# A change to a kernel

A Trainium2 kernel in raw Bass. Each change is traced through the code before it is run; then its result is given, and at the end why.

## The inputs

From the reference program:

~~~python
D_MODEL = 1024
BATCH = 1
SEQ = 512
DEPTH = 2
DEC_BATCH = 8
DEC_SEQ = 1
PAST_LEN = 1024
PAGE_SIZE = 128
N_MIXERS = 2
N_GLA_LAYERS = (DEPTH + 1) // 2
N_NSA_LAYERS = DEPTH // 2
D_FF = 4 * D_MODEL
EPS = 1e-6
GLA_HEADS = 4
GLA_DK_TOT = D_MODEL // 2
GLA_DV_TOT = D_MODEL
GLA_DK = GLA_DK_TOT // GLA_HEADS
GLA_DV = GLA_DV_TOT // GLA_HEADS
GLA_GATE_RANK = 16
GLA_TAU = 16.0
GLA_CHUNK = 64
GLA_IN = 2 * GLA_DK_TOT + 2 * GLA_DV_TOT + GLA_GATE_RANK
NSA_HEADS = 16
NSA_KV_HEADS = 4
NSA_GROUP = NSA_HEADS // NSA_KV_HEADS
HEAD_DIM = D_MODEL // NSA_HEADS
NSA_QD = NSA_HEADS * HEAD_DIM
NSA_KVD = NSA_KV_HEADS * HEAD_DIM
NSA_IN = NSA_QD + 6 * NSA_KVD + 3 * NSA_HEADS
L_CMP = 32
CMP_STRIDE = 16
CMP_HIDDEN = 4 * HEAD_DIM
L_SLC = 64
SLC_RATIO = L_SLC // CMP_STRIDE
N_SEL = 16
WINDOW = 512
NSA_QBLOCK = 64
ROT_DIM = HEAD_DIM // 4
ROPE_THETA = 500000.0
kernel_name = 'gla_nsa_hybrid_step'
~~~

The reference program's inputs, by name, type and shape:

~~~text
x_prompt: float32 [1, 512, 1024]
x_sample: float32 [8, 1, 1024]
state_gla: float32 [1, 8, 4, 128, 256]
cache_k_cmp: float32 [1, 80, 128, 4, 64]
cache_v_cmp: float32 [1, 80, 128, 4, 64]
cache_k_slc: float32 [1, 80, 128, 4, 64]
cache_v_slc: float32 [1, 80, 128, 4, 64]
cache_k_win: float32 [1, 8, 512, 4, 64]
cache_v_win: float32 [1, 8, 512, 4, 64]
page_table: int32 [8, 8]
norm_mix: float32 [2, 1024]
norm_mlp: float32 [2, 1024]
mlp_up: float32 [2, 1024, 4096]
mlp_down: float32 [2, 4096, 1024]
gla_w_in: float32 [1, 1024, 3088]
gla_w_gate2: float32 [1, 16, 512]
gla_b_gate: float32 [1, 512]
gla_g_out: float32 [1, 256]
gla_w_out: float32 [1, 1024, 1024]
nsa_w_in: float32 [1, 1024, 2608]
nsa_b_gate: float32 [1, 48]
nsa_g_q: float32 [1, 64]
nsa_g_k: float32 [1, 3, 64]
nsa_g_kcmp: float32 [1, 64]
nsa_cmp_pe: float32 [1, 2, 32, 64]
nsa_cmp_w1: float32 [1, 2, 32, 64, 256]
nsa_cmp_b1: float32 [1, 2, 256]
nsa_cmp_w2: float32 [1, 2, 256, 64]
nsa_w_out: float32 [1, 1024, 1024]
~~~

## The kernel

This version passes the check below. Parts that the changes do not touch are left out, as marked.

~~~python
import numpy as np
import concourse.bass as bass
from concourse import mybir
from contextlib import ExitStack
F32 = mybir.dt.float32
F32R = mybir.dt.float32r
BF16 = mybir.dt.bfloat16
I32 = mybir.dt.int32
ALU = mybir.AluOpType
ACT = mybir.ActivationFunctionType
AX = mybir.AxisListType
D = 1024
NP = 512
NS = 8
T = NP + NS
HT = T // 2
DC = D // 128
FF = 4 * D
FC = FF // 128
TT = NP // 128
EPS = 1e-6
NEG = -1e30
GH, DK, DV = 4, 128, 256
TAU = 16.0
RANK = 16
# ... lines 26 to 32 left out
CS = 16
NB = PAST // CS - 1
NBP = NP // CS - 1
# ... lines 36 to 42 left out
KOFF = [TT * SUB * (s * (s + 1) // 2) for s in range(NSUB + 1)]
TILE_GLA_IN, TILE_GLA_OUT, TILE_FF0, TILE_NSA_IN, TILE_NSA_OUT, TILE_FF1, N_TILES = 0, 6, 8, 24, 29, 31, 47
PANELS = 4
BLOCKS = 2 * DC
CONSTS = {}
def _constant_columns():
    at = 0
# ... lines 50 to 57 left out
def _parameter_columns():
    at = 0
# ... lines 60 to 65 left out
def trunk(nc, ins, outs):
    ctx = ExitStack()
    with ctx:
# ... lines 69 to 77 left out
        at = {}
# ... lines 79 to 91 left out
        ring = carve("ring", 2 * 4096).rearrange("p (s c n) -> p s c n", s=2, c=8)
# ... lines 93 to 103 left out
        def P(name):
            a, n = PARAMS[name]
            return param[:, a:a + n]
        def part(name, start, *shape):
            return nc.alloc_sbuf_tensor_at(name, [128, *shape], F32R, offset=mem_base + 4 * start)
# ... lines 109 to 125 left out
        gr = carve("gr", DC * T).rearrange("p (c t) -> p c t", t=T)
        gv = carve("gv", 5 * D).rearrange("p (t n) -> p t n", n=D)
        assert used[0] == phase + 15520
        go = carve("go", DC * T).rearrange("p (c t) -> p c t", t=T)
        qe2 = carve("qe", 2 * NP).rearrange("p (s t) -> p s t", s=2)
        qp2 = carve("qp", 2 * NP).rearrange("p (s t) -> p s t", s=2)
        kd2 = carve("kd", 2 * NP).rearrange("p (s t) -> p s t", s=2)
        kp2 = carve("kp", 2 * KOFF[-1]).rearrange("p (s t) -> p s t", s=2)
        grank = carve("grank", T)[0:RANK, :]
        gw2 = carve("gw2", GH * DK)[0:RANK, :]
        wgr = carve("wgr", DC * RANK).rearrange("p (c n) -> p c n", n=RANK)
        sel = carve("sel", NS * 128)[0:NS, :].rearrange("b (s p) -> b s p", s=NS)
        elast = carve("elast", 2 * TT).rearrange("p (s c) -> p s c", s=2)
        edec = carve("edec", GH * NS).rearrange("p (h b) -> p h b", h=GH)
        logs = cols("kp", 0, GH * T).rearrange("p (h t) -> p h t", t=T)
        osq = carve("osq", 2 * NP).rearrange("p (v t) -> p v t", v=2)
        s0 = ring.rearrange("p s c n -> p (s c n)").rearrange("p (b h v) -> p b h v", b=NS, h=GH)
        gh_part = [part("gh_high", at["go"][0], DC, T), part("gh_rest", at["hT"][0], DC, T)]
        gw_high2 = part("gw_high", at["gr"][0], 2, DC, 256)
# ... lines 145 to 150 stand in the diff
        xin = cols("gr", 0, 4096).rearrange("p (t n) -> p t n", n=D)
        xins = cols("gv", 0, D)[0:NS, :]
        yout = cols("gq", 0, 4 * D).rearrange("p (t n) -> p t n", n=D)
        youts = cols("gv", 0, D)[0:NS, :]
        used[0] = phase
        nq = carve("nq", DC * T).rearrange("p (c t) -> p c t", t=T)
        nk = carve("nk", 4 * T).rearrange("p (c t) -> p c t", t=T)
        kvt = carve("kvt", 5 * 12 * 128).rearrange("p (t n) -> p t n", t=5)
        gates = carve("gates", 5 * 48).rearrange("p (t n) -> p t n", t=5)
# ... lines 160 to 166 left out
        assert used[0] <= phase + 15520
# ... lines 168 to 219 left out
        def sem(name):
            return ctx.enter_context(nc.semaphore(name))
        full = [sem(f"full{s}") for s in range(4)]
        free = [sem(f"free{s}") for s in range(4)]
        tile_in = [sem(f"tile_in{s}") for s in range(2)]
        tile_used = [sem(f"tile_used{s}") for s in range(2)]
# ... lines 226 to 231 left out
        x_ready = sem("x_ready")
        sq_ready = sem("sq_ready")
        sum_ready = sem("sum_ready")
        h_ready = sem("h_ready")
        gx_ready = sem("gx_ready")
        h_high_ready, h_rest_ready = sem("h_high_ready"), sem("h_rest_ready")
# ... lines 238 to 243 stand in the diff
        pw_high_ready, pw_rest_ready = sem("pw_high_ready"), sem("pw_rest_ready")
        u_high_ready, u_rest_ready = sem("u_high_ready"), sem("u_rest_ready")
        scale_ready = sem("scale_ready")
        dve_chain, act_chain, pool_chain = sem("dve_chain"), sem("act_chain"), sem("pool_chain")
        gz_ready = sem("gz_ready")
        gv_ready = sem("gv_ready")
# ... lines 250 to 269 left out
        ogd_ready = sem("ogd_ready")
        qe_ready = sem("qe_ready")
        osq_ready = sem("osq_ready")
        on_ready = sem("on_ready")
        og_ready = sem("og_ready")
# ... lines 275 to 286 left out
        gate_biased = sem("gate_biased")
# ... lines 288 to 337 left out
        def product(name, s):
            assert name not in turn
            turn[name] = (s, count[s])
            count[s] += 1
# ... lines 342 to 365 left out
        for what, n in GLA_STEPS:
            if what in ("kt", "at", "u", "o", "om", "vb"):
                product((what, n), {"at": 3, "u": 0, "o": 1}.get(what, 2))
        product("omd", 3)
        for n in range(DC):
            product(("gout", n), n % 2)
        def mlp_products(layer):
            product(("ms", 2 * layer + 1), 2)
            looped(("ff", layer), BLOCKS, [0, 1, 2, 3], PANELS)
        mlp_products(0)
        chunks = [("kv", j) for j in range(12)] + [("q", c) for c in range(DC)]
        is_roped = [kind == "q" or j in ROPED for kind, j in chunks]
        turned = [sum(is_roped[:n]) for n in range(len(chunks) + 1)]
        def steps():
# ... lines 380 to 396 stand in the diff
                    yield what, r, 0
            for r in range(10):
                for sp in range(8):
                    yield "x", r, sp
                    if r or sp:
                        yield ("m", r, sp - 1) if sp else ("m", r - 1, 7)
                    if (r % 5, sp) == (1, 0):
                        yield "pb", r // 5, 0
                    if r and sp in (1, 3, 5):
                        yield from tail({1: "g", 3: "c", 5: "cn"}[sp], r - 1)
            yield "m", 9, 7
            for what in ("g", "c"):
                yield what, 9, 0
        for what, r, sp in compression_steps():
            if what == "pb":
                product(("pb", r), 2)
            elif what == "x":
                product(("xt2", r, sp), 2 + sp % 2)
# ... lines 415 to 435 left out
        for what, n in attention_steps():
# ... lines 437 to 453 left out
        def where(name, i=None, n=0):
            if i is None:
                return turn[name]
            slots, base, per = turn[name]
            s = n % len(slots)
            return slots[s], i * per + (base[s] + n // len(slots))
        def claim(eng, name, i=None, n=0):
            s, k = where(name, i, n)
            if not isinstance(k, int) or k > 0:
                eng.wait_ge(free[s], k)
            return slot[s], full[s]
        def await_product(eng, name, i=None, n=0):
            s, k = where(name, i, n)
            eng.wait_ge(full[s], k + 1)
            return slot[s], free[s]
        def tok(ps):
# ... lines 470 to 492 left out
        def _(sp):
# ... lines 494 to 511 left out
            sp.dma_start(sel.rearrange("b s p -> b (s p)"), ins["sel"]).then_inc(gla_small_in, 16)
# ... lines 513 to 516 left out
            for g in range(2):
                sp.wait_ge(tile_used[g], TILE_GLA_OUT // 2)
# ... lines 519 to 547 left out
            for kv in range(2):
                if kv == 0:
                    sp.wait_ge(tile_used[1], (TILE_NSA_OUT - 1) // 2)
# ... lines 551 to 555 left out
            sp.dma_start(gate_rows[:, :], gates[0:NS, TT, :]).then_inc(gates_saved, 16)
# ... lines 557 to 563 left out
            def win_load(cache, m, wait):
# ... lines 565 to 573 left out
        def _(pool):
            chain = [0]
            def link(ins_):
                chain[0] += 1
                ins_.then_inc(pool_chain, 1)
                pool.wait_ge(pool_chain, chain[0])
            nc.gpsimd.memset(eps_col, EPS).then_inc(bf_ready, 1)
            nc.gpsimd.memset(cols("zerosb", 0, 256), 0.0).then_inc(bf_ready, 1)
            def decay_keys(h):
                pool.wait_ge(dif_exp, h + 1)
                pool.wait_ge(gz_ready, 2 * GH)
                for s in range(NSUB):
                    w = SUB * (s + 1)
                    part = kp2[:, h % 2, KOFF[s]:KOFF[s + 1]].rearrange("p (c j) -> p c j", c=TT)
                    keys = gk[:, h, 0:NP].rearrange("p (c j) -> p c j", c=TT)[:, :, 0:w]
                    last = nc.gpsimd.tensor_tensor(part, part, keys, ALU.mult)
                last.then_inc(kp_ready, 1)
            def gla_weights_rest(n):
                t, columns, high = gla_weights(n)
                pool.wait_ge(gw_high_ready, n + 1)
                high = high if t < 4 else high[:, :, :]
                nc.gpsimd.tensor_tensor(gw_rest2[:, t % 2, :, columns], ring[:, t % 2, :, columns], high.bitcast(F32),
                                        ALU.subtract).then_inc(gw_rest_ready, 1)
            pool.wait_ge(wgr_high_ready, 1)
            nc.gpsimd.tensor_tensor(wgr_part[1][:, :, :], wgr, wgr_part[0][:, :, :].bitcast(F32), ALU.subtract)\
                .then_inc(wgr_rest_ready, 1)
            gla_weights_rest(0)
            for c in range(DC // 2):
                pool.wait_ge(gh_high_ready, c + 1)
                nc.gpsimd.tensor_tensor(gh_part[1][:, c, :], hT[:, c, :], gh_part[0][:, c, :].bitcast(F32),
                                        ALU.subtract).then_inc(gh_rest_ready[0], 1)
            for n in range(1, 6 * 4):
# ... lines 606 to 611 stand in the diff
                elif what == "st":
# ... lines 613 to 626 stand in the diff
            def rows_load(r):
                kv, g = r // 5, r % 5
                if g < 4:
                    gather(rows16[r % 2], "k_cmp" if kv == 0 else "v_cmp", g, rows_in[r % 2])
                else:
                    src = outs[4 + 2 * kv].rearrange("l o (n s) k d -> (l o n) (s k d)", s=CS)
                    pool.dma_start(rows16[r % 2][0:NP // CS, :], src).then_inc(rows_in[r % 2], 16)
            def projection_rest(n):
                pool.wait_ge(pw_high_ready, n + 1)
                t = TILE_NSA_IN + n // 4
                nc.gpsimd.tensor_tensor(pw_part[n % 2][1][:, :, :], ring[:, t % 2, :, 128 * (n % 4):128 * (n % 4) + 128],
                                        pw_part[n % 2][0][:, :, :].bitcast(F32), ALU.subtract).then_inc(pw_rest_ready, 1)
                if n % 4 == 3:
                    pool.wait_ge(pw_rest_ready, n + 1)
                    pool.sem_inc(tile_used[t % 2], 1)
# ... lines 642 to 644 left out
            for c in range(DC // 2):
                pool.wait_ge(ph_high_ready, c + 1)
                nc.gpsimd.tensor_tensor(u_part[1][:, c, :], hT[:, c, :], u_part[0][:, c, :].bitcast(F32),
                                        ALU.subtract).then_inc(ph_rest_ready[0], 1)
            for what, n in steps():
                if what == "z" and n + 2 < len(chunks):
                    projection_rest(n + 2)
                elif what == "sw":
                    pool.wait_ge(full[where(("sw", n))[0]], where(("sw", n))[1] + 1)
                    nc.gpsimd.tensor_tensor(z4[:, n % 4, :], z4[:, n % 4, :], C("cos"), ALU.mult).then_inc(cos_ready, 1)
                elif what == "gates":
                    pool.wait_ge(rows_known, 1)
                    last_z = where(("z", len(chunks) - 1))
                    pool.wait_ge(full[last_z[0]], last_z[1] + 1)
                    rows_load(0)
            for r in range(10):
                nr = 128 if r % 5 < 4 else NP // CS
                pool.wait_ge(rows_in[r % 2], 16 * (r // 2 + 1))
                rows = rows16[r % 2][0:nr, :].rearrange("p (s k d) -> p k s d", s=CS, k=KV)
                for sp in range(8):
                    if r or sp > 1:
                        r0, sp0 = (r, sp - 2) if sp > 1 else (r - 1, sp + 6)
                        pool.wait_ge(full[2 + sp % 2], where(("xt2", r0, sp0))[1] + 1)
                    if (r, sp) == (0, 2):
                        pool.wait_ge(roped, turned[len(chunks)])
# ... lines 670 to 699 left out
        def _(act):
            chain = [0]
            def link(ins_):
                chain[0] += 1
                ins_.then_inc(act_chain, 1)
                act.wait_ge(act_chain, chain[0])
            roots = [0]
            def root(out, name):
                ps, fr = await_product(act, name)
                nc.scalar.activation(halves(out), tok(ps), ACT.Sqrt, bias=eps_col).then_inc(root_ready, 1)
# ... lines 710 to 721 left out
            nc.scalar.activation(wgr_part[0][:, :, :], wgr, ACT.Copy).then_inc(wgr_high_ready, 1)
            def gla_weights_high(n):
                t, columns, high = gla_weights(n)
                if n % 4 == 0:
                    act.wait_ge(tile_in[t % 2], 16 * (t // 2 + 1))
# ... lines 727 to 732 left out
            for c in range(DC):
                act.wait_ge(h_ready, c + 1)
                nc.scalar.activation(gh_part[0][:, c, :], hT[:, c, :], ACT.Copy).then_inc(gh_high_ready, 1)
            ps, fr = await_product(act, "grank")
            nc.scalar.activation(halves(grank), ps[0:RANK, :, 0:HT], ACT.Copy).then_inc(grank_ready, 1)
            act.wait_ge(grank_ready, 1)
            act.sem_inc(fr, 1)
            for n in range(GH):
                ps, fr = await_product(act, ("gq", n))
                nc.scalar.activation(halves(gq[:, n, :]), tok(ps), ACT.Copy, scale=DK ** -0.5).then_inc(gz_ready, 1)
# ... lines 743 to 746 left out
            for h in range(GH):
                ps, fr = await_product(act, ("gate", h))
                nc.scalar.activation(halves(cum[:, h, :]), tok(ps), ACT.Identity,
                                     bias=P("gla_b")[:, h:h + 1]).then_inc(gate_lin, 1)
                act.wait_ge(gate_lin, h + 1)
                act.sem_inc(fr, 1)
            for n in range(GH):
                ps, fr = await_product(act, ("gk", n))
                nc.scalar.activation(halves(gk[:, n, :]), tok(ps), ACT.Copy).then_inc(gz_ready, 1)
                act.wait_ge(gz_ready, GH + n + 1)
# ... lines 757 to 763 left out
            def exps_query(h):
# ... lines 765 to 767 left out
                if h >= 2:
                    act.wait_ge(full[1], where(("o", h - 2))[1] + 1)
# ... lines 770 to 772 left out
            for n in range(20):
# ... lines 774 to 779 left out
                nc.scalar.activation(dst, ps[0:rows, 0, 0:256], ACT.Copy).then_inc(gv_ready, 1)
# ... lines 781 to 790 left out
                elif n in (7, 11):
                    exps_query(n // 8)
                elif n in (8, 13):
                    exps_key(n // 9)
            for n in range(DC):
                ps, fr = await_product(act, ("gr", n))
                link(nc.scalar.activation(halves(gr[:, n, :]), tok(ps), ACT.Silu))
# ... lines 798 to 803 stand in the diff
                    if h >= 2:
                        act.wait_ge(full[0], where(("u", h - 2))[1] + 1)
                    nc.scalar.activation(kdt2[:, h % 2, :, :], ps[:, 0, :].rearrange("p (c k) -> p c k", c=TT),
                                         ACT.Copy).then_inc(kdt_ready, 1)
                    act.wait_ge(kdt_ready, h + 1)
                    act.sem_inc(fr, 1)
# ... lines 810 to 813 left out
                elif what == "o":
                    ps, fr = await_product(act, ("o", h))
                    nc.scalar.activation(go[:, 2 * h:2 * h + 2, 0:NP], ps[:, :, :], ACT.Copy).then_inc(go_ready, 1)
                    act.wait_ge(go_ready, h + 1)
                    act.sem_inc(fr, 1)
                elif what == "sq":
                    nc.scalar.activation(osq, go[:, 2 * h:2 * h + 2, 0:NP], ACT.Square).then_inc(osq_ready, 1)
                elif what == "nr":
                    ps, fr = await_product(act, ("om", h))
                    if h >= 2:
                        act.wait_ge(on_ready, h - 1)
                    nc.scalar.activation((rstd2 if h % 2 else rstd)[:, 0:NP], ps[:, 0, :], ACT.Sqrt,
                                         bias=eps_col).then_inc(root_ready, 1)
# ... lines 827 to 849 stand in the diff
                    act.wait_ge(tile_in[t % 2], 16 * (t // 2 + 1))
                nc.scalar.activation(pw_part[n % 2][0][:, :, :], ring[:, t % 2, :, 128 * (n % 4):128 * (n % 4) + 128],
                                     ACT.Copy).then_inc(pw_high_ready, 1)
            def feed_forward(layer, x_before):
                base = TILE_FF1 if layer else TILE_FF0
                def weights_high(i, k):
                    s = (base + k // 4) % 2
                    if k % 4 == 0:
                        act.wait_ge(tile_in[s], i * 32 + 16 * ((base + k // 4) // 2 + 1))
                    nc.scalar.activation(w_part[k % 4][0][:, :, :], ring[:, s, :, 128 * (k % 4):128 * (k % 4) + 128],
                                         ACT.Copy).then_inc(w_high_ready, 1)
                if layer == 0:
                    act.wait_ge(gs_out[0], 32)
                    act.wait_ge(gs_out[1], 32)
                else:
                    act.wait_ge(kv_out, 160)
                for c in range(DC):
                    square(x_before, 2 * layer + 1, c)
                    act.wait_ge(gx_ready, DC * layer + c + 1)
                    nc.scalar.activation(h_part[0][:, c, :], gx2[:, c % 2, :], ACT.Copy).then_inc(h_high_ready, 1)
                    if c in (5, 6):
                        weights_high(0, 2 * c - 10)
                        weights_high(0, 2 * c - 9)
                def panel(i, last):
                    for n in range(BLOCKS):
                        ps, fr = await_product(act, ("ff", layer), i, n)
                        done = i * DC + (PANELS * DC * layer + n + 1)
                        if n < DC:
                            if n >= 2:
                                act.wait_ge(u_rest_ready, i * DC + (PANELS * DC * layer + n - 1))
                            nc.scalar.activation(halves(usq2[:, n % 2, :]), tok(ps), ACT.Relu).then_inc(relu_ready, 1)
                            act.wait_ge(relu_ready, done)
# ... lines 882 to 884 left out
                        elif layer == 0 and n < BLOCKS - 2:
                            projection_high(n - (BLOCKS - 4))
                        if n < DC:
                            act.wait_ge(usq_ready, done)
                            nc.scalar.activation(u_part[0][:, n, :], usq2[:, n % 2, :], ACT.Copy)\
# ... lines 890 to 897 left out
            for c in range(DC):
                act.wait_ge(h_ready, DC + c + 1)
                nc.scalar.activation(u_part[0][:, c, :], hT[:, c, :], ACT.Copy).then_inc(ph_high_ready, 1)
            def root_of(n, k):
                ps, fr = await_product(act, ("nm", n))
# ... lines 903 to 905 left out
                nc.scalar.activation(halves(nr2[:, k % 2, :]), tok(ps), ACT.Sqrt, bias=eps_col).then_inc(root_ready, 1)
# ... lines 907 to 909 left out
            for n, (kind, j) in enumerate(chunks):
# ... lines 911 to 913 left out
                if is_roped[n]:
                    nc.scalar.activation(halves(sq4[:, n % 4, :]), tok(ps), ACT.Square)
                nc.scalar.activation(halves(z4[:, n % 4, :]), tok(ps), ACT.Copy).then_inc(z_ready, 1)
                act.wait_ge(z_ready, n + 1)
                act.sem_inc(fr, 1)
                if n + 2 < len(chunks):
# ... lines 920 to 923 left out
            root_of(len(chunks) - 1, k_roots)
            act.wait_ge(gate_biased, 1)
            nc.scalar.activation(gates[:, 0:TT, :], gates[:, 0:TT, :], ACT.Sigmoid)
            nc.scalar.activation(gates[0:NS, TT, :], gates[0:NS, TT, :], ACT.Sigmoid).then_inc(gates_ready, 1)
            for what, r, sp in compression_steps():
                kv, g = r // 5, r % 5
                rows_turned = (8 if g < 4 else 2) * HH
                if what == "x":
                    if g == 0:
# ... lines 933 to 939 stand in the diff
                    ps, fr = await_product(act, ("xt2", r, sp))
                    if r or sp > 1:
                        act.wait_ge(full_mm, 8 * r + sp - 1)
                    w = 512 if g < 4 else 128
                    nc.scalar.activation(xt_part[0][:, sp % 2, 0:w], ps[:, 0, 0:w], ACT.Copy).then_inc(xt_high_ready, 1)
                elif what == "g":
                    ps, fr = await_product(act, ("hid", r))
                    act.wait_ge(bias_ready, kv + 1)
                    if r:
                        act.wait_ge(full[2], where(("c", r - 1))[1] + 1)
# ... lines 950 to 984 left out
            for what, n in exps_behind():
# ... lines 986 to 988 left out
                elif what == "s":
# ... lines 990 to 992 left out
                    if n >= 3:
                        act.wait_ge(full[2], where(("t", n - 3))[1] + 1)
# ... lines 995 to 1001 left out
                elif what == "t":
# ... lines 1003 to 1006 left out
                    nc.scalar.activation(ptt[:, n % 2, :, 0:w], ps[:, :, 0:w], ACT.Copy).then_inc(pt_ready, 1)
                    act.wait_ge(pt_ready, n + 1)
                    act.sem_inc(fr, 1)
                elif what == "ct":
                    ps, fr = await_product(act, ("ct", n))
                    if n:
                        act.wait_ge(full[3], where(("ao", n - 1))[1] + 1)
                    nc.scalar.activation(pct[0:NBP, :, :], ps[0:NBP, :, :].rearrange("p a (u q) -> p (a u) q", u=4),
                                         ACT.Copy).then_inc(pct_ready, 1)
                    act.wait_ge(pct_ready, n + 1)
                    act.sem_inc(fr, 1)
                elif what == "pv" and n % 8 == 7:
                    ps, fr = await_product(act, ("ao", n // 8))
                    nc.scalar.activation(no[:, n // 8, 0:NP], ps[:, 0, :], ACT.Copy).then_inc(no_ready, 1)
# ... lines 1021 to 1027 left out
            for m in range(24):
# ... lines 1029 to 1031 left out
                nc.scalar.activation(kt2[m % 2], ps.rearrange("p a n -> p (a n)"), ACT.Copy).then_inc(kt_ready, 1)
# ... lines 1033 to 1055 left out
        def _(dve):
            chain = [0]
            def link(ins_):
                chain[0] += 1
                ins_.then_inc(dve_chain, 1)
                dve.wait_ge(dve_chain, chain[0])
# ... lines 1062 to 1104 left out
            for c in range(DC // 2, DC):
                dve.wait_ge(gh_high_ready, c + 1)
                nc.vector.tensor_tensor(gh_part[1][:, c, :], hT[:, c, :], gh_part[0][:, c, :].bitcast(F32),
                                        ALU.subtract).then_inc(gh_rest_ready[1], 1)
# ... lines 1109 to 1111 left out
            for h in range(GH):
                nc.vector.tensor_tensor_scan(cum[:, h, 0:NP], C("reset"), cum[:, h, 0:NP], 0.0,
                                             ALU.mult, ALU.add).then_inc(cum_ready, 1)
            def decay_exponents(h):
                c3 = cum[:, h, 0:NP].rearrange("p (c j) -> p c j", c=TT)
                if h == 0:
                    dve.wait_ge(cum_ready, GH)
                if h >= 2:
                    dve.wait_ge(full[3], where(("at", h - 2))[1] + 1)
                    dve.wait_ge(full[2], where(("kt", h - 2))[1] + 1)
# ... lines 1122 to 1127 left out
                for s in range(NSUB):
                    w = SUB * (s + 1)
                    ref = SUB * s + SUB // 2 - 1
                    part = kp2[:, h % 2, KOFF[s]:KOFF[s + 1]].rearrange("p (c j) -> p c j", c=TT)
# ... lines 1132 to 1134 left out
            def decay_keys(h):
                dve.wait_ge(dif_exp, h + 1)
                dve.wait_ge(gz_ready, 2 * GH)
# ... lines 1138 to 1140 left out
            def decay_queries(h):
                dve.wait_ge(qe_exp, h + 1)
                nc.vector.tensor_tensor(qe2[:, h % 2, :], qe2[:, h % 2, :], gq[:, h, 0:NP], ALU.mult).then_inc(qe_ready, 1)
            def causal(h):
                ps, fr = await_product(dve, ("at", h))
                if h >= 2:
                    dve.wait_ge(full[1], where(("o", h - 2))[1] + 1)
# ... lines 1148 to 1170 left out
            for what, n in GLA_STEPS:
# ... lines 1172 to 1177 left out
                elif what == "at":
# ... lines 1179 to 1181 left out
                elif what == "vb":
                    ps, fr = await_product(dve, ("vb", n))
                    vb = ps.rearrange("p a (h v) -> p (a h) v", h=2)
                    for h in range(GH):
                        dve.wait_ge(s0_scaled, GH * n + h + 1)
                        nc.vector.scalar_tensor_tensor(s0[:, n, h, :], vb[:, h, :], gk[:, h, NP + n:NP + n + 1],
                                                       s0[:, n, h, :], ALU.mult, ALU.add).then_inc(s0_new, 1)
                    dve.wait_ge(s0_new, GH * (n + 1))
                    dve.sem_inc(fr, 1)
                elif what == "nr":
                    scale = (rstd2 if n % 2 else rstd)[:, 0:NP]
                    reciprocal_root(scale)
                    for v in range(2):
                        last = nc.vector.scalar_tensor_tensor(go[:, 2 * n + v, 0:NP], go[:, 2 * n + v, 0:NP],
# ... lines 1196 to 1201 stand in the diff
                last = nc.vector.scalar_tensor_tensor(by_head[:, :, v, :], by_head[:, :, v, :], P("gla_g")[:, v:v + 1],
# ... lines 1203 to 1208 stand in the diff
                    nc.vector.tensor_tensor(halves(xT[:, c, :]), halves(xT[:, c, :]), tok(ps), ALU.add)\
                        .then_inc(x_ready, 1)
                    dve.wait_ge(x_ready, before + c + 1)
                    dve.sem_inc(fr, 1)
                    nc.vector.tensor_scalar(gx2[:, c % 2, :], xT[:, c, :],
                                            P("norm")[:, DC * (2 * layer + 1) + c:DC * (2 * layer + 1) + c + 1],
                                            None, ALU.mult).then_inc(gx_ready, 1)
                    add_squares(2 * layer + 1, c)
                    dve.wait_ge(h_high_ready, DC * layer + c + 1)
                    nc.vector.tensor_tensor(h_part[1][:, c, :], gx2[:, c % 2, :], h_part[0][:, c, :].bitcast(F32),
                                            ALU.subtract).then_inc(h_rest_ready, 1)
                    if c in (5, 6):
                        weights_rest(layer, 0, 2 * c - 10)
                        weights_rest(layer, 0, 2 * c - 9)
            def weights_rest(layer, i, k):
                base = TILE_FF1 if layer else TILE_FF0
                s = (base + k // 4) % 2
                done = i * BLOCKS + (PANELS * BLOCKS * layer + k + 1)
                dve.wait_ge(w_high_ready, done)
                nc.vector.tensor_tensor(w_part[k % 4][1][:, :, :], ring[:, s, :, 128 * (k % 4):128 * (k % 4) + 128],
                                        w_part[k % 4][0][:, :, :].bitcast(F32), ALU.subtract).then_inc(w_rest_ready, 1)
                if k % 4 == 3:
                    dve.wait_ge(w_rest_ready, done)
                    dve.sem_inc(tile_used[s], 1)
            def feed_forward(layer, before):
                ps, fr = await_product(dve, ("ms", 2 * layer + 1))
# ... lines 1235 to 1237 left out
                def panel(i, last):
                    for n in range(BLOCKS):
                        ps, fr = await_product(dve, ("ff", layer), i, n)
                        if n < DC:
                            u = usq2[:, n % 2, :]
                            done = i * DC + (PANELS * DC * layer + n + 1)
                            dve.wait_ge(relu_ready, done)
                            nc.vector.tensor_tensor(u, u, u, ALU.mult).then_inc(usq_ready, 1)
                        else:
                            c = n - DC
                            gx = gx2[:, c % 2, :]
                            nc.vector.tensor_tensor(halves(gx), tok(ps), halves(rstd_sq), ALU.mult).then_inc(scale_ready, 1)
                            dve.wait_ge(scale_ready, i * DC + (PANELS * DC * layer + c + 1))
                            dve.sem_inc(fr, 1)
                            nc.vector.tensor_tensor(xT[:, c, :], xT[:, c, :], gx, ALU.add).then_inc(x_ready, 1)
                        if n < BLOCKS - 4 or not last:
                            weights_rest(layer, i, n + 4)
                        if n < DC:
                            dve.wait_ge(u_high_ready, done)
                            nc.vector.tensor_tensor(u_part[1][:, n, :], u, u_part[0][:, n, :].bitcast(F32),
                                                    ALU.subtract).then_inc(u_rest_ready, 1)
# ... lines 1259 to 1266 left out
            for c in range(DC // 2, DC):
                dve.wait_ge(ph_high_ready, c + 1)
                nc.vector.tensor_tensor(u_part[1][:, c, :], hT[:, c, :], u_part[0][:, c, :].bitcast(F32),
                                        ALU.subtract).then_inc(ph_rest_ready[1], 1)
# ... lines 1271 to 1276 left out
            def add_rotated(n):
# ... lines 1278 to 1285 left out
                nc.vector.tensor_tensor(dst, sq4[:, n % 4, :], z4[:, n % 4, :], ALU.add).then_inc(roped, 1)
            k = 0
            for what, n in steps():
                kind, j = chunks[n]
                if what == "nm":
                    reciprocal_root(nr2[:, k % 2, :])
                    gain = P("g_q") if kind == "q" else P("g_k")[:, j // 4:j // 4 + 1]
                    z = z4[:, n % 4, :]
                    nc.vector.scalar_tensor_tensor(z, z, gain, nr2[:, k % 2, :], ALU.mult, ALU.mult).then_inc(normed, 1)
# ... lines 1295 to 1297 left out
                elif what == "sw":
                    ps, fr = await_product(dve, ("sw", n))
                    link(nc.vector.tensor_tensor(halves(sq4[:, n % 4, :]), tok(ps), halves(C("sin")), ALU.mult))
                    dve.sem_inc(fr, 1)
                    if n + 1 == len(chunks) or not is_roped[n + 1]:
                        add_rotated(n)
                elif what == "tok":
                    ps, fr = await_product(dve, ("tok", n))
                    nc.vector.tensor_copy(kvt[:, 0:TT, 128 * j:128 * j + 128], ps[:, 0, :].rearrange("p (t n) -> p t n", t=TT))
# ... lines 1307 to 1319 stand in the diff
                    link(nc.vector.tensor_copy(x[:, s, 512:514], cols("zerosb", 0, 2)))
            for what, r, sp in compression_steps():
                kv, g = r // 5, r % 5
                nb = NB if g < 4 else NBP
                if what == "pb":
                    ps, fr = await_product(dve, ("pb", r))
                    nc.vector.tensor_tensor(hid_bias[:, 2 * r:2 * r + 2], ps[:, 0, 0:2],
                                            P("cmp_b1")[:, 2 * r:2 * r + 2], ALU.add).then_inc(bias_ready, 1)
                    dve.wait_ge(bias_ready, r + 1)
                    dve.sem_inc(fr, 1)
                elif what == "x":
                    if g == 0:
                        dve.wait_ge(w1_in, 16 * (kv + 1))
                        for j in (sp, sp + 8):
                            column = P("cmp_pe")[:, 16 * kv + j:16 * kv + j + 1]
# ... lines 1335 to 1344 left out
                        nc.vector.tensor_tensor(w1_part[1][:, sp::8, :], w1[:, sp::8, :],
                                                w1_part[0][:, sp::8, :].bitcast(F32), ALU.subtract).then_inc(w1_rest_ready, 1)
# ... lines 1347 to 1349 left out
                    nc.vector.tensor_tensor(xt_part[1][:, sp % 2, 0:w], ps[:, 0, 0:w],
                                            xt_part[0][:, sp % 2, 0:w].bitcast(F32), ALU.subtract).then_inc(xt_rest_ready, 1)
# ... lines 1352 to 1382 left out
            for what, n in attention_steps():
                if what == "cs":
# ... lines 1385 to 1405 left out
                    nc.vector.tensor_tensor(pcs[:, n % 2, :, :], pcs[:, n % 2, :, :],
                                            cw[2].unsqueeze(2).to_broadcast([128, 8, NBP]), ALU.mult).then_inc(pc_ready, 1)
                elif what == "s":
# ... lines 1409 to 1414 left out
                    nc.vector.tensor_scalar(sm[:, 0:2], sm[:, 4:6], -HD ** -0.5, None, ALU.mult).then_inc(neg_max, 1)
# ... lines 1416 to 1503 left out
        def _(pe):
# ... lines 1505 to 1534 left out
            def split_products(ps, weights, x, wait=None):
                (high, rest), (x_high, x_rest) = weights, x
                for k in range(DC):
                    if wait is not None:
                        wait(k)
                    for w, m in ((high, x_high), (high, x_rest), (rest, x_high)):
                        for a in range(2):
                            last = mm(ps[0:w.shape[2], a, 0:HT], w[:, k, :], m[:, k, HT * a:HT * a + HT],
                                      start=k == 0 and w is high and m is x_high, stop=k == DC - 1 and w is rest)
                return last
# ... lines 1545 to 1547 left out
            def gla_products(name, first_block, count):
                for n in range(count):
                    t, columns, high = gla_weights(first_block + n)
# ... lines 1551 to 1556 left out
            def tile_products(name, t, first, chunks=4, moving=hk):
                tile_wait(t)
                for n in range(chunks):
                    ps, fu = claim(pe, (name, first + n))
                    last = dense(ps, lambda k: ring[:, t % 2, k, 128 * n:128 * n + 128], moving, DC)
                    last.then_inc(fu, 1)
                pe.wait_ge(fu, where((name, first + n))[1] + 1)
                pe.sem_inc(tile_used[t % 2], 1)
            gla_products("gq", 0, GH)
            pe.wait_ge(grank_ready, 1)
            for h in range(GH):
                ps, fu = claim(pe, ("gate", h))
                dense(ps, lambda k: gw2[:, DK * h:DK * h + DK], lambda k: grank, 1).then_inc(fu, 1)
            gla_products("gk", GH, GH)
            for n in range(20):
                t, q = n % 5, n // 5
                if t == 0:
                    pe.wait_ge(gw_rest_ready, 2 * GH + 2 * q + 2)
# ... lines 1575 to 1582 left out
                if n % 10 == 9:
                    pe.wait_ge(fu, where(("gv", n))[1] + 1)
                    pe.sem_inc(tile_used[q // 2], 1)
# ... lines 1586 to 1588 left out
            def decode_out(b):
                for h in range(GH):
                    pe.wait_ge(s0_new, GH * b + h + 1)
# ... lines 1592 to 1597 left out
            for what, h in GLA_STEPS:
# ... lines 1599 to 1637 left out
                elif what == "vb":
                    if h:
                        decode_out(h - 1)
                    ps, fu = claim(pe, ("vb", h))
                    for a in range(2):
                        last = mm(ps[:, a, :], sel[:, h, :], gv[0:NS, TT, 512 * a:512 * a + 512], start=True, stop=True)
                    last.then_inc(fu, 1)
                elif what == "om":
                    pe.wait_ge(osq_ready, h + 1)
                    ps, fu = claim(pe, ("om", h))
                    for v in range(2):
                        last = mm(ps[:, 0, :], C("mean_v"), osq[:, v, :], start=v == 0, stop=v == 1)
                    last.then_inc(fu, 1)
            decode_out(NS - 1)
            pe.wait_ge(osq_ready, GH + 1)
            ps, fu = claim(pe, "omd")
            squares_d = osq[:, 0, 0:DC * NS].rearrange("p (h v b) -> p h v b", v=2, b=NS)
# ... lines 1655 to 1664 stand in the diff
                    for n in range(BLOCKS):
                        pe.wait_ge(w_rest_ready, i * BLOCKS + (PANELS * BLOCKS * layer + n + 1))
                        ps, fu = claim(pe, ("ff", layer), i, n)
                        if first and n == 0:
                            wait = lambda k: pe.wait_ge(h_rest_ready, DC * layer + k + 1)
                        elif n == DC:
                            wait = lambda k: pe.wait_ge(u_rest_ready, i * DC + (PANELS * DC * layer + k + 1))
                        else:
                            wait = None
                        split_products(ps, w_part[n % 4], h_part if n < DC else u_part, wait).then_inc(fu, 1)
# ... lines 1675 to 1679 left out
            for what, n in steps():
                kind, j = chunks[n]
                if what == "z":
                    pe.wait_ge(pw_rest_ready, n + 1)
                    ps, fu = claim(pe, ("z", n))
                    split_products(ps, pw_part[n % 2], u_part,
                                   wait=(lambda k: pe.wait_ge(ph_rest_ready[k // 4], k % 4 + 1)) if n == 0 else None).then_inc(fu, 1)
# ... lines 1687 to 1712 left out
            for what, r, sp in compression_steps():
                kv, g = r // 5, r % 5
                nr, nb, seqs = (128, NB, 2) if g < 4 else (NP // CS, NBP, 1)
# ... lines 1716 to 1926 left out
def constants():
# ... lines 1928 to 1951 left out
    sel = np.zeros((NS, NS, 128), np.float32)
    sel[np.arange(NS), np.arange(NS)] = 1
    return np.concatenate(parts, 1), sel.reshape(NS, -1)
def kernel(**inputs):
# ... lines 1956 to 1963 left out
    def columns(v):
# ... lines 1965 to 1980 left out
    const, sel = constants()
# ... lines 1982 to 2010 left out
~~~

## The check

Each version is built for the chip and then run in the instruction-level simulator with its race detector on. The run must end, and the outputs must be finite and agree with the reference within bounds. A version can fail by a data race, a semaphore race, a deadlock, NaN or inf, wrong values, a read of memory that it has not written, or a refusal by the build. The simulator fills memory that was never written with NaN and refuses most reads of bytes that still belong to an earlier tile.

## Change 1, to the kernel above

~~~diff
--- before.py
+++ after.py
@@ -145,6 +145,9 @@
         gw_high_r = [part("gw_high_r0", at["osq"][0], DC, 128), part("gw_high_r1", at["grank"][0], DC, 128)]
         gw_rest2 = part("gw_rest", at["ring"][0], 2, DC, 512)
         wgr_part = [part("wgr_high", at["cum"][0], DC, RANK), part("wgr_rest", at["wgr"][0], DC, RANK)]
+        go_part = [part("go_high", at["qp"][0], DC, T), part("go_rest", at["go"][0], DC, T)]
+        go_high_w = [part(f"go_w_high{j}", at[name][0], DC, 128) for j, name in enumerate(("grank", "qe", "sel", "osq"))]
+        assert at["kp"][0] + at["kp"][1] >= at["qp"][0] + DC * T
         sT = cols("hT", 0, 2 * D).rearrange("p (s c v) -> p s c v", s=2, c=TT)
         kdt2 = cols("hT", 2 * D, 2 * NP).rearrange("p (s c k) -> p s c k", s=2, c=TT)
         at2 = cols("hT", 3 * D, 2 * NP).rearrange("p (s c i) -> p s c i", s=2, c=TT)
@@ -238,6 +241,10 @@
         gh_high_ready, gw_high_ready, gw_rest_ready = sem("gh_high_ready"), sem("gw_high_ready"), sem("gw_rest_ready")
         gh_rest_ready = [sem("gh_first_rest_ready"), sem("gh_second_rest_ready")]
         wgr_high_ready, wgr_rest_ready = sem("wgr_high_ready"), sem("wgr_rest_ready")
+        go_high_ready, gow_high_ready = sem("go_high_ready"), sem("gow_high_ready")
+        go_rest_ready = {e: sem(f"go_rest_{e}") for e in ("heads", "last_head", "decode")}
+        gow_rest_ready = sem("gow_rest_ready")
+        og_last_ready = sem("og_last_ready")
         w_high_ready, w_rest_ready = sem("w_high_ready"), sem("w_rest_ready")
         ph_high_ready = sem("ph_high_ready")
         ph_rest_ready = [sem("ph_first_rest_ready"), sem("ph_second_rest_ready")]
@@ -380,17 +387,17 @@
             for n in range(len(chunks) + 3):
                 if n < len(chunks):
                     yield "z", n
+                elif n == len(chunks):
+                    yield "gates", 0
                 if 0 <= n - 2 < len(chunks) and is_roped[n - 2]:
                     yield "sw", n - 2
                 if 0 <= n - 1 < len(chunks) and is_roped[n - 1]:
                     yield "nm", n - 1
                 if 0 <= n - 3 < len(chunks) and chunks[n - 3][0] == "kv":
                     yield "tok", n - 3
-                if n == len(chunks):
-                    yield "gates", 0
         product(("ms", 2), 2)
         for what, n in steps():
-            product((what, n), {"z": n % 2, "nm": 2, "sw": 3, "tok": 2 + n % 2, "gates": 3}[what])
+            product((what, n), {"z": n % 2, "nm": 2, "sw": 3, "tok": 2 + n % 2, "gates": 0}[what])
         def compression_steps():
             def tail(what, r):
                 if what != "cn" or r < 5:
@@ -606,6 +613,16 @@
                 gla_weights_rest(n)
                 if n in (13, 15):
                     decay_keys((n - 13) // 2)
+            def out_weights_rest(n):
+                s, columns = (TILE_GLA_OUT + n // 4) % 2, slice(128 * (n % 4), 128 * (n % 4) + 128)
+                pool.wait_ge(gow_high_ready, n + 1)
+                nc.gpsimd.tensor_tensor(gw_rest2[:, s, :, columns], ring[:, s, :, columns],
+                                        go_high_w[n % 4][:, :, :].bitcast(F32), ALU.subtract).then_inc(gow_rest_ready, 1)
+            def out_rest(h):
+                pool.wait_ge(go_high_ready, h + 1)
+                nc.gpsimd.tensor_tensor(go_part[1][:, 2 * h:2 * h + 2, 0:NP], go[:, 2 * h:2 * h + 2, 0:NP],
+                                        go_part[0][:, 2 * h:2 * h + 2, 0:NP].bitcast(F32), ALU.subtract)\
+                    .then_inc(go_rest_ready["heads"], 1)
             for what, n in GLA_STEPS:
                 if what == "db":
                     decay_keys(n)
@@ -613,14 +630,22 @@
                     pool.wait_ge(st_ready, n + 1)
                     pool.dma_start(outs[2].rearrange("l b h k v -> (l b h) k v")[n, :, :],
                                    sT[:, n % 2, TT - 1, :]).then_inc(gs_out[n % 2], 16)
-                elif what == "nr":
+                elif what == "nr" and n < 3:
                     pool.wait_ge(on_ready, n + 1)
                     o2, r2 = go[:, 2 * n:2 * n + 2, 0:NP], gr[:, 2 * n:2 * n + 2, 0:NP]
                     nc.gpsimd.tensor_tensor(o2, o2, r2, ALU.mult).then_inc(og_ready, 1)
+                    if n == 2:
+                        out_weights_rest(0)
+                        out_rest(0)
+                        out_rest(1)
                 elif what == "vb" and n % 4 == 3:
                     pool.wait_ge(s0_new, GH * (n + 1))
                     pool.dma_start(outs[3].rearrange("l b h k v -> k (l b) h v")[:, n - 3:n + 1, :, :],
                                    s0[:, n - 3:n + 1, :, :]).then_inc(s0_out[n // 4], 16)
+            out_weights_rest(1)
+            out_rest(2)
+            for n in range(2, DC):
+                out_weights_rest(n)
             def gather(dst, cache, g, s):
                 pool.indirect_dma_start(out=dst, out_offset=None, in_=ins[cache],
                                         in_offset=bass.IndirectOffsetOnAxis(ap=rows_of[:, g:g + 1], axis=0)).then_inc(s, 16)
@@ -798,6 +823,13 @@
                 act.sem_inc(fr, 1)
                 if n + 2 < DC:
                     gla_weights_high(18 + n)
+            def out_weights_high(n):
+                nc.scalar.activation(go_high_w[n % 4][:, :, :], ring[:, (TILE_GLA_OUT + n // 4) % 2, :,
+                                                                    128 * (n % 4):128 * (n % 4) + 128],
+                                     ACT.Copy).then_inc(gow_high_ready, 1)
+            def out_high(h):
+                nc.scalar.activation(go_part[0][:, 2 * h:2 * h + 2, 0:NP], go[:, 2 * h:2 * h + 2, 0:NP], ACT.Copy)\
+                    .then_inc(go_high_ready, 1)
             for what, h in GLA_STEPS:
                 if what == "kt":
                     ps, fr = await_product(act, ("kt", h))
@@ -827,23 +859,43 @@
                     roots[0] += 1
                     act.wait_ge(root_ready, roots[0])
                     act.sem_inc(fr, 1)
+                    if h == 2:
+                        act.wait_ge(tile_in[TILE_GLA_OUT % 2], 16 * (TILE_GLA_OUT // 2 + 1))
+                        out_weights_high(0)
+                        for done in range(2):
+                            act.wait_ge(og_ready, done + 1)
+                            out_high(done)
                 elif what == "vb":
                     if h % 4 == 0:
                         act.wait_ge(s0_in[h // 4], 16)
                     for k in range(GH):
                         nc.scalar.activation(s0[:, h, k, :], s0[:, h, k, :], ACT.Copy,
                                              scale=edec[:, k, h:h + 1]).then_inc(s0_scaled, 1)
+            out_weights_high(1)
+            act.wait_ge(og_ready, 3)
+            out_high(2)
             act.wait_ge(od_full, 2)
             od = slot[3][:, 1, 0:DC * NS].rearrange("p (b c) -> p c b", b=NS)
             nc.scalar.activation(go[:, :, NP:T], od, ACT.Copy).then_inc(go_ready, 1)
             nc.scalar.activation(osq[:, 0, 0:DC * NS].rearrange("p (c b) -> p c b", b=NS), od, ACT.Square)\
                 .then_inc(osq_ready, 1)
             ps, fr = await_product(act, "omd")
+            out_weights_high(2)
             act.wait_ge(on_ready, GH)
             nc.scalar.activation(rstd[:, 0:GH * NS], ps[:, 0, 0:GH * NS], ACT.Sqrt, bias=eps_col).then_inc(root_ready, 1)
             roots[0] += 1
             act.wait_ge(root_ready, roots[0])
             act.sem_inc(fr, 1)
+            act.wait_ge(ogd_ready, 1)
+            nc.scalar.activation(go_part[0][:, :, NP:T], go[:, :, NP:T], ACT.Copy).then_inc(go_high_ready, 1)
+            act.wait_ge(og_last_ready, 1)
+            out_high(3)
+            out_weights_high(3)
+            for n in range(4, DC):
+                ps, fr = await_product(act, ("gout", n - 4))
+                if n == 4:
+                    act.wait_ge(tile_in[(TILE_GLA_OUT + 1) % 2], 16 * ((TILE_GLA_OUT + 1) // 2 + 1))
+                out_weights_high(n)
             def projection_high(n):
                 t = TILE_NSA_IN + n // 4
                 if n % 4 == 0:
@@ -933,7 +985,7 @@
                         if sp == 0:
                             act.wait_ge(w1_in, 16 * (kv + 1))
                             if kv == 0:
-                                act.wait_ge(full[3], where(("gates", 0))[1] + 1)
+                                act.wait_ge(full[0], where(("gates", 0))[1] + 1)
                         if kv:
                             act.wait_ge(full_mm, 8 * (r - 1) + sp + 1)
                         nc.scalar.activation(w1_part[0][:, sp::8, :], w1[:, sp::8, :], ACT.Copy).then_inc(w1_high_ready, 1)
@@ -1196,6 +1248,9 @@
                                                               P("gla_g")[:, v:v + 1], scale, ALU.mult, ALU.mult)
                     last.then_inc(on_ready, 1)
             scale = rstd[:, 0:GH * NS]
+            o_last, r_last = go[:, 2 * GH - 2:2 * GH, 0:NP], gr[:, 2 * GH - 2:2 * GH, 0:NP]
+            dve.wait_ge(on_ready, GH)
+            nc.vector.tensor_tensor(o_last, o_last, r_last, ALU.mult).then_inc(og_last_ready, 1)
             reciprocal_root(scale)
             by_head = go[:, :, NP:T].rearrange("p (h v) b -> p h v b", v=2)
             for v in range(2):
@@ -1203,6 +1258,13 @@
                                                       scale.rearrange("p (h b) -> p h b", b=NS), ALU.mult, ALU.mult)
             link(last)
             nc.vector.tensor_tensor(go[:, :, NP:T], go[:, :, NP:T], gr[:, :, NP:T], ALU.mult).then_inc(ogd_ready, 1)
+            dve.wait_ge(go_high_ready, 4)
+            nc.vector.tensor_tensor(go_part[1][:, :, NP:T], go[:, :, NP:T], go_part[0][:, :, NP:T].bitcast(F32),
+                                    ALU.subtract).then_inc(go_rest_ready["decode"], 1)
+            dve.wait_ge(go_high_ready, 5)
+            nc.vector.tensor_tensor(go_part[1][:, 2 * GH - 2:2 * GH, 0:NP], o_last,
+                                    go_part[0][:, 2 * GH - 2:2 * GH, 0:NP].bitcast(F32), ALU.subtract)\
+                .then_inc(go_rest_ready["last_head"], 1)
             def add_to_x(name, before, layer):
                 for c in range(DC):
                     ps, fr = await_product(dve, (name, c))
@@ -1307,13 +1369,12 @@
                     nc.vector.tensor_copy(kvt[0:NS, TT, 128 * j:128 * j + 128], ps[0:NS, 1, 0:128]).then_inc(kvt_ready, 1)
                     dve.wait_ge(kvt_ready, j + 1)
                     dve.sem_inc(fr, 1)
-                elif what == "gates":
-                    ps, fr = await_product(dve, ("gates", 0))
-                    link(nc.vector.tensor_tensor(gates[:, 0:TT, :], ps[:, 0, 0:TT * 48].rearrange("p (t n) -> p t n", n=48),
-                                                 P("gate_b").unsqueeze(1).to_broadcast([128, TT, 48]), ALU.add))
-                    link(nc.vector.tensor_tensor(gates[0:NS, TT, :], ps[0:NS, 0, TT * 48:5 * 48], P("gate_b")[0:NS, :], ALU.add))
-                    dve.sem_inc(fr, 1)
-                    dve.sem_inc(gate_biased, 1)
+            ps, fr = await_product(dve, ("gates", 0))
+            link(nc.vector.tensor_tensor(gates[:, 0:TT, :], ps[:, 0, 0:TT * 48].rearrange("p (t n) -> p t n", n=48),
+                                         P("gate_b").unsqueeze(1).to_broadcast([128, TT, 48]), ALU.add))
+            link(nc.vector.tensor_tensor(gates[0:NS, TT, :], ps[0:NS, 0, TT * 48:5 * 48], P("gate_b")[0:NS, :], ALU.add))
+            dve.sem_inc(fr, 1)
+            dve.sem_inc(gate_biased, 1)
             dve.wait_ge(bf_ready, 3)
             for x in xt_part:
                 for s in range(2):
@@ -1655,10 +1716,20 @@
             for v in range(2):
                 last = mm(ps[:, 0, 0:GH * NS], C("mean_v"), squares_d[:, :, v, :], start=v == 0, stop=v == 1)
             last.then_inc(fu, 1)
-            pe.wait_ge(og_ready, GH)
-            pe.wait_ge(ogd_ready, 1)
-            tile_products("gout", TILE_GLA_OUT, 0, moving=lambda k: go[:, k, :])
-            tile_products("gout", TILE_GLA_OUT + 1, 4, moving=lambda k: go[:, k, :])
+            for n in range(DC):
+                t, columns = TILE_GLA_OUT + n // 4, slice(128 * (n % 4), 128 * (n % 4) + 128)
+                def wait(k):
+                    if n == 0 and k == 0:
+                        pe.wait_ge(go_rest_ready["heads"], 3)
+                        pe.wait_ge(go_rest_ready["decode"], 1)
+                    elif n == 0 and k == 2 * GH - 2:
+                        pe.wait_ge(go_rest_ready["last_head"], 1)
+                pe.wait_ge(gow_rest_ready, n + 1)
+                ps, fu = claim(pe, ("gout", n))
+                split_products(ps, (go_high_w[n % 4], gw_rest2[:, t % 2, :, columns]), go_part, wait).then_inc(fu, 1)
+                if n % 4 == 3:
+                    pe.wait_ge(fu, where(("gout", n))[1] + 1)
+                    pe.sem_inc(tile_used[t % 2], 1)
             def feed_forward(layer):
                 mean_square(2 * layer + 1)
                 def panel(i, first):
~~~

### Trace

1. Hunks in order.
- Carves: `go_part` (high at `qp`, DC×T; rest over `go`), `go_high_w[0..3]` at `grank`, `qe`, `sel`, `osq`, 1024 columns each.
- New semaphores: `go_high_ready`, `gow_high_ready`, `go_rest_ready` ×3, `gow_rest_ready`, `og_last_ready`.
- `steps()`: "gates" moves ahead of `sw`/`nm`/`tok` at n = 20, and to slot 0.
- Pool: `out_weights_rest`, `out_rest`; the gate multiply covers heads 0–2 only.
- ACT: `out_weights_high`, `out_high`; `full[3]` becomes `full[0]` for gates.
- DVE: last-head multiply, two rest subtractions, gates block moved after the loop.
- - PE: `gout` through `split_products`, in a loop which releases `tile_used`.

2. Extents, in columns counted from `qe`: `qe` 0, `qp` 1024, `kd` 2048, `kp` 3072, then `grank` 520, `gw2` 512, `wgr` 128, `sel` 1024, `elast` 8, `edec` 32, `osq` 1024. `go_high_w[0]` covers `grank` and 504 columns of `gw2`. Both are consumed by the "gate" products, which ACT awaited earlier. `go_high` needs 4160 columns, so `kp` must hold 2112. `logs` already takes 2080. SUB is left out; with SUB = 32, KOFF[-1] = 4·32·10 = 1280 and `kp` = 2560, so the assert would hold. `go_high_w[0]` has the same shape and address as `gw_high_r1`, an accepted form.

3. Counts. `go_high_ready`, all incremented by ACT: h0→1, h1→2, h2→3, decode→4, h3→5. Pool waits for 1, 2, 3 and DVE for 4, 5, each matching its producer. `gow_high_ready` and `gow_rest_ready` run 1..8 in order of n on both engines. `go_rest_ready["heads"]` reaches 3. `og_ready` reaches 3, and ACT waits for 1, 2, 3. `tile_used[0]` gets one increment at n = 3 and `tile_used[1]` one at n = 7, the same as the two removed `tile_products` calls. No count is off.

4. Does `out_high` overwrite `qp`/`kd`/`kp` while they are live? Chunk c of `go_part[0]` spans 520c to 520c+520 from `qp`. Heads 0 and 1 cover columns 0–2080: both slots of `qp2`, both of `kd2`, and 32 columns of `kp2` slot 0. These writes issue at ("nr", 2) on ACT, so "at" 3 and "kt" 3 must be complete. ACT awaits ("kt", h) and ("o", h) itself, and "o" 3 follows "at" 3 on PE. Whether those come before ("nr", 2) depends on GLA_STEPS, which is left out. `out_high(2)` comes after the loop, where ACT has awaited ("o", 3).

5. `out_weights_high(1)` writes `qe`, which the "o" products read. It stands after the loop, so `await_product(act, ("o", h))` at h = 3 orders it. `out_weights_high(2)` writes `sel`, read by the "vb" matmuls. It follows `await_product(act, "omd")`, and "omd" is issued on PE after every "vb". The Trainium skill, "TensorE: Matmul & The Clock Gate", states that matmuls complete in program order, so that wait covers them. `out_weights_high(3)` writes `osq`. The last PE reader is "omd", already awaited. ACT's own Square into `osq` was waited for by PE through `osq_ready`.

6. Slot reuse for n = 4..7. ACT does `await_product(act, ("gout", n - 4))` before it rewrites `go_high_w[n % 4]`. Pool's read of that buffer precedes `gow_rest_ready`, which PE waited for before that product. For a cycle check: gout 0 needs `last_head`, which needs `go_high_ready` 5, and ACT raises that before the loop. `claim` of gout 2 needs DVE's `add_to_x`, which comes after DVE's two new subtractions. ACT takes `fr` here without incrementing it, and DVE still frees the slot. The chain has no cycle.

7. In-place rests over `go`. `out_rest(h)` waits for `go_high_ready` h+1, which follows ACT's wait on `og_ready`, which follows pool's multiply. ACT's Square read of `go` precedes `on_ready` through "om". On DVE the decode rest waits for 4 and the last-head rest for 5. ACT's `og_last_ready` wait orders the multiply before `out_high(3)`. `dve.wait_ge(on_ready, GH)` orders DVE's own read after write. Columns NP:T and 0:NP are disjoint. PE reads the decode columns in half a = 1 from k = 0, and `go_rest_ready["decode"]` is waited there.

8. The ring as weight source. `s0 = ring.rearrange(...)` with b = 8, h = 4, v = 256 gives 1024 columns per b. So b = 0..3 is ring slot 0 and b = 4..7 is ring slot 1. Tile 6 lands in slot 0 and tile 7 in slot 1. The SP lines that gate these loads on `s0_out` are left out. `out_weights_high(0)` waits for `tile_in[0]` ≥ 64 inside the loop at ("nr", 2). Tile 6 cannot land before `s0[:, 0:4]` has been stored, and that store is pool's DMA at ("vb", 3), which needs ACT's scaling of "vb" 0..3 and the state load. If ("nr", 2) came before ("vb", 3), ACT would block for ever. `decode_out(3)` reads `s0[:, 3]` on PE at ("vb", 4), so tile 6 may need that step as well. The position of ("nr", 2) in GLA_STEPS is left out. A norm step for head 2 of 4 is late in the phase, and pool's `n == 2` block sits at the same step as ACT's. `gw_rest2[:, s, :, columns]` is written over the same ring bytes that ACT copied, behind `gow_high_ready`. n = 4 waits for `tile_in[1]` ≥ 64.

9. Release of the ring. The next loads into slot s follow `tile_used`, raised after `pe.wait_ge(fu, ...)` at n = 3 and n = 7. By then all ACT and pool accesses to that slot precede `gow_rest_ready`. The feed-forward buffers `w_part` and `h_part` have carve lines that are left out. Their first ACT writes follow `gx_ready`, raised per chunk c after gout c. If `h_part` overlapped `go` or `qp`, chunk c writes would meet later gout reads. For `go` that already held in the version before. For `qp`..`kp`, `grank`, `qe`, `sel` and `osq` it is new. `weights_high(0, ...)` at c = 5 writes `w_part[0]` and `w_part[1]` while gout 6 and 7 still read `go_high_w[2]`, `go_high_w[3]` and `go_part`. The addresses cannot be formed from the printed lines, so this stays open.

10. Gates on slot 0. z uses n % 2 for n = 0..19, so z 18 is the last earlier product on slot 0, freed by ACT. The gates claim waits for that free. DVE now frees slot 0 after its loop, and no later product in `steps()` uses slot 0, so the delay blocks nothing. Slot 3 loses one product, and `where` recomputes its numbers. ACT's wait was updated to `full[0]`. Pool's "gates" branch runs earlier, behind `full[last_z]`, ahead of its "sw" 18 and 19 multiplies. `rows_load(0)` fills `rows16[0]`, whose carve is left out. It still waits for the last z, the same guard as before. `rows_known` must not depend on "sw" 18; its producer is unseen. `free[0]` gets increments from ACT and then DVE, ordered by the product between them.

11. Operand legality. Pool touches SBUF only. The F32R outputs come from ACT Copy and from subtracts, the forms used for `gh_part`. `w.shape[2]` is 128 for both weight parts. `C`-free matmuls use N = 260, within one bank.

12. Weighing. No printed line gives a certain fault. The open points are the order of GLA_STEPS (steps 4 and 8) and the unseen carves (step 9); each could give a race or a deadlock. The riskiest new access that the printed lines decide is the rewrite of `sel` and `osq` as weight buffers, closed by `await_product(act, "omd")`. The forecast is a pass, with a data race as the next most likely outcome.

Verdict before the run: it passes the check (chance of passing: 66 in 100).

### Result

The version deadlocked.

~~~text
DeadlockException: Deadlock detected!
simulate(): machine quiescent with 43 timeline(s) still parked — deadlock:
  core 0 I-1116: parked on SemWait { wait: SyncWait { sync_type: semaphore, id: 101, ant_name: Some("full1"), wait_mode: sem_ge_imm, wait_value: Some(26), wait_reg: None }, receive_overhead_ns: 8 }
  core 0 I-17139: parked on SemWait { wait: SyncWait { sync_type: semaphore, id: 110, ant_name: Some("tile_used0"), wait_mode: sem_ge_reg, wait_value: None, wait_reg: Some("SP_tmp_122") }, receive_overhead_ns: 0 }
  core 0 I-3619: parked on SemWait { wait: SyncWait { sync_type: semaphore, id: 120, ant_name: Some("sq_ready"), wait_mode: sem_ge_imm, wait_value: Some(9), wait_reg: None }, receive_overhead_ns: 11 }
  core 0 I-377: parked on SemWait { wait: SyncWait { sync_type: semaphore, id: 134, ant_name: Some("gow_high_ready"), wait_mode: sem_ge_imm, wait_value: Some(8), wait_reg: None }, receive_overhead_ns: 35 }
  core 0 I-8283: parked on SemWait { wait: SyncWait { sync_type: semaphore, id: 105, ant_name: Some("free1"), wait_mode: sem_ge_imm, wait_value: Some(25), wait_reg: None }, receive_overhead_ns: 29 }
[cut]
~~~

## Trying a fix

PE's wait for `free1` at 25 and the wait for `full1` at 26 fit gout 3: its claim needs gout 1 freed, and ACT awaits gout 3 before `out_weights_high(7)`. Pool's 8 on `gow_high_ready` is that same n = 7. The wait for `sq_ready` at 9 is likely DVE's `add_squares(1, 0)`: the first norm would account for 8, and ACT's `square` for chunk 0 stands in `feed_forward`, behind the new `for n in range(4, DC)` loop. So ACT waits for PE, PE for DVE's chunk 1, DVE for ACT. Step 6 missed this edge. The message is cut; `tile_used0` merely follows. A repair must let ACT square chunk c before it awaits gout c+1. Interleaving the four weight copies with the chunks does so and keeps both buffer guards.

~~~diff
--- before.py
+++ after.py
@@ -892,9 +892,4 @@
             out_high(3)
             out_weights_high(3)
-            for n in range(4, DC):
-                ps, fr = await_product(act, ("gout", n - 4))
-                if n == 4:
-                    act.wait_ge(tile_in[(TILE_GLA_OUT + 1) % 2], 16 * ((TILE_GLA_OUT + 1) // 2 + 1))
-                out_weights_high(n)
             def projection_high(n):
                 t = TILE_NSA_IN + n // 4
@@ -917,4 +912,9 @@
                     act.wait_ge(kv_out, 160)
                 for c in range(DC):
+                    if layer == 0 and c < DC // 2:
+                        ps, fr = await_product(act, ("gout", c))
+                        if c == 0:
+                            act.wait_ge(tile_in[(TILE_GLA_OUT + 1) % 2], 16 * ((TILE_GLA_OUT + 1) // 2 + 1))
+                        out_weights_high(c + DC // 2)
                     square(x_before, 2 * layer + 1, c)
                     act.wait_ge(gx_ready, DC * layer + c + 1)
~~~

ACT now awaits only gout c before squaring chunk c, so DVE can finish that chunk and free its slot for gout c+2. Copies 4 to 7 keep their order, count and `tile_in[1]` guard, and precede the next tiles' copies at c = 5. The remaining risk is an overlap of `h_part` or `w_part` with the new operands, whose carves are left out: chunks are now written while later gout products read, which could show a race. A pass is somewhat likelier. Chance of passing: 66 in 100.

The patched version passed the check.

The run confirms that the interleaved copies end the deadlock; the patched version was not run on a chip. The patch cures the fault. The forecast has "DVE can finish that chunk and free its slot", but `dve.sem_inc(fr, 1)` already precedes `add_squares`; what the patch lets DVE do is reach the next chunk. The try's "must let ACT square chunk c before it awaits gout c+1" is stricter than needed: gout 1 and gout 2 complete without chunk 0's square, and the cycle closes only at gout 3, whose slot DVE frees in trip c = 1, after ACT has squared and copied chunk 0. Given up: copies 4 to 7 no longer start ahead of `feed_forward` and its `gs_out` waits.

## Why change 1 failed

The rule comes from the code: beyond the release of gout 0, slot 1 is reached in DVE's loop only after ACT has entered `feed_forward`. The `add_to_x` waits were harmless before the change because ACT awaited no gout product. A chip would hang too (not run): the Trainium skill, "Debugging Trainium Hangs", lists unsatisfiable semaphore waits as a cause.

The trace in hindsight. Step 6 went wrong: "`claim` of gout 2 needs DVE's `add_to_x` ... The chain has no cycle." It checked gout 0 and gout 2 and assumed that DVE moves through `add_to_x` without ACT. Gout 2 does get its slot, because `dve.sem_inc(fr, 1)` comes early in trip c = 0. The last trip was never traced. Even without the left-out body of `add_squares`, the printed `dve.wait_ge(h_high_ready, DC * layer + c + 1)` holds DVE in trip c = 0, before it can free gout 1's slot, which the claim of gout 3 needs. Step 12's "No printed line gives a certain fault" is therefore false.

Step 4 miscounted: with `0:NP`, heads 0 and 1 end at column 1560 + 512 = 2072, which is 24 columns of `kp`, not 32. The lines that would settle steps 4, 8 and 9 stay unprinted, and the check raised nothing there in the patched version.

To carry over. When an engine gains a wait on a product that uses rotating PSUM slots, follow the last trip back through `claim` to the engine that frees the slot. List every wait which that engine passes before that release, those of its earlier trips included; if one is fed only by code that comes after the new wait on the newly waiting engine, the waits form a cycle. A wait that stands after the release does not hold that release back.
